# A change to a kernel

A Trainium2 kernel in Tile. Each change is traced through the code before it is run; then its result is given, and at the end why.

## The inputs

From the reference program:

~~~python
D_MODEL = 1024
BATCH = 1
SEQ = 512
DEPTH = 2
N_MIXERS = 2
N_A = (DEPTH + 1) // 2
N_B = DEPTH // 2
N_SUB = 3
D_FF = 2816
FFN_RES = 0.5
EPS = 1e-6
MLA_HEADS = 16
Q_LORA = 384
KV_LORA = 256
QK_NOPE = 64
QK_ROPE = 32
V_HEAD = 64
ROPE_THETA = 10000.0
Q_BLOCK = 128
DIL_GROUPS = ((128, 1), (512, 4), (2048, 16))
N_GROUPS = 3
DIL_HEADS = 16
DIL_HEAD_DIM = 64
DIL_BLOCK = 128
DIL_WIDTH = DIL_HEADS * DIL_HEAD_DIM
N_BUCKETS = 32
MAX_DISTANCE = 2048
kernel_name = "hybrid_mla_dilated_macaron"
_drawn_inputs = setup_inputs
def setup_inputs(seed: int = 0) -> dict:
    key = jax.random.key(seed)
    ks = jax.random.split(key, 20)
    D = D_MODEL
    nrm = lambda k, shape, fan: jax.random.normal(k, shape, jnp.float32) * fan ** -0.5
    return {
        "x": jax.random.normal(ks[0], (BATCH, SEQ, D), jnp.float32),
        "c": jax.random.normal(ks[1], (BATCH, D), jnp.float32),
        "norm_pre": 1.0 + 0.05 * jax.random.normal(ks[2], (DEPTH, N_SUB, D), jnp.float32),
        "norm_post": 1.0 + 0.05 * jax.random.normal(ks[3], (DEPTH, N_SUB, D), jnp.float32),
        "w_mod": nrm(ks[4], (DEPTH, D, N_SUB * 3 * D), D) * 0.5,
        "b_mod": 0.02 * jax.random.normal(ks[5], (DEPTH, N_SUB * 3 * D), jnp.float32),
        "ffn_w_gate": nrm(ks[6], (DEPTH, 2, D, D_FF), D),
        "ffn_w_up": nrm(ks[7], (DEPTH, 2, D, D_FF), D),
        "ffn_w_down": nrm(ks[8], (DEPTH, 2, D_FF, D), D_FF),
        "mla_w_in": nrm(ks[9], (N_A, D, Q_LORA + KV_LORA + QK_ROPE), D),
        "mla_q_norm": 1.0 + 0.05 * jax.random.normal(ks[10], (N_A, Q_LORA), jnp.float32),
        "mla_w_q_up": nrm(ks[11], (N_A, Q_LORA, MLA_HEADS * (QK_NOPE + QK_ROPE)), Q_LORA),
        "mla_kv_norm": 1.0 + 0.05 * jax.random.normal(ks[12], (N_A, KV_LORA), jnp.float32),
        "mla_w_kv_up": nrm(ks[13], (N_A, KV_LORA, MLA_HEADS * (QK_NOPE + V_HEAD)), KV_LORA),
        "mla_w_o": nrm(ks[14], (N_A, MLA_HEADS * V_HEAD, D), MLA_HEADS * V_HEAD),
        "dil_w_in": nrm(ks[15], (N_B, D, N_GROUPS * 3 * DIL_WIDTH), D),
        "dil_w_o": nrm(ks[16], (N_B, DIL_WIDTH, D), DIL_WIDTH),
        "rel_bias": 0.5 * jax.random.normal(ks[17], (N_BUCKETS, N_GROUPS * DIL_HEADS), jnp.float32),
    }
def setup_inputs(seed=0):
    import zlib
    import numpy as np
    out = dict(_drawn_inputs(seed))
    spreads = {}
    factors = {'mla_q_norm': 8.0, 'mla_kv_norm': 3.641}
    for name, (base, spread) in spreads.items():
        noise = np.random.default_rng([zlib.crc32(name.encode()), seed]).standard_normal(out[name].shape)
        drawn = base * np.exp(spread * noise) if base else spread * noise
        out[name] = __import__('jax').numpy.asarray(drawn.astype(out[name].dtype))
    for name, factor in factors.items():
        out[name] = (out[name] * factor).astype(out[name].dtype)
    return out
~~~

## The kernel

This version passes the check below. Parts that the changes do not touch are left out, as marked.

~~~python
from contextlib import ExitStack
import concourse.bass as bass
import concourse.tile as tile
from concourse import mybir
from concourse.masks import make_identity
F32 = mybir.dt.float32
F32R = mybir.dt.float32r
AF = mybir.ActivationFunctionType
ALU = mybir.AluOpType
PSUM = bass.MemoryType.PSUM
P = 128
SEQ = 512
D = 1024
# ... lines 14 to 36 stand in the diff
    def __init__(self, parts):
        self.parts = [x.rearrange("p (k c) -> p k c", c=P) for x in parts]
    def __getitem__(self, at):
        rows, k, cols = at
        return self.parts[k // 4][rows, k % 4, cols]
class Trunk:
    def __init__(self, ctx, tc, a):
        self.ctx, self.tc, self.nc, self.a = ctx, tc, tc.nc, a
        nc = tc.nc
        self.cp = ctx.enter_context(tc.tile_pool(name="const", bufs=1))
        self.ring = ctx.enter_context(tc.tile_pool(name="ring", bufs=SLOTS))
        self.sl = ctx.enter_context(tc.tile_pool(name="sl", bufs=SLICES))
# ... lines 49 to 57 stand in the diff
        small = self.cp.tile([P, 144 + 48 + 48 + 5], F32, name="small")
        nc.sync.dma_start(small, a["small"])
        self.bmod = small[:, 0:144].rearrange("p (l n k) -> p l n k", l=2, n=9)
        self.gpre = small[:, 144:192].rearrange("p (l n k) -> p l n k", l=2, n=3)
        self.gpost = small[:, 192:240].rearrange("p (l n k) -> p l n k", l=2, n=3)
        self.glat = small[:, 240:245]
        self.ident = self.cp.tile([P, P], F32, name="ident")
        make_identity(nc, self.ident)
        self.ones = self.cp.tile([P, 1], F32, name="ones")
        nc.vector.memset(self.ones, 1.0)
        self.mhalf = self.cp.tile([P, 4], F32, name="mhalf")
        nc.vector.memset(self.mhalf, -0.5)
        self.A = self.cp.tile([P, 2, 3, KT], F32, name="mA")
        self.S = self.cp.tile([P, 2, 3, KT], F32, name="mS")
        self.G = self.cp.tile([P, 2, 3, KT], F32, name="mG")
    def bank(self, tag="mm"):
        return self.ps.tile([P, SEQ], F32, tag=tag, name=tag)
    def s(self, dtype=F32):
        return self.sl.tile([P, SEQ], dtype, tag="s", name="s")
    def t(self, tag, bufs=2):
        return self.tmp.tile([P, SEQ], F32, tag=tag, name=tag, bufs=bufs)
    def load(self, src):
        n = src.shape[-1]
        raw = self.ring.tile([P, CH], F32, tag="raw", name="raw", bufs=RAW)[:, :n]
        self.nc.sync.dma_start(raw, src)
        return raw
    def weights(self, src, flat=False):
        raw = self.load(src)
        n = src.shape[-1]
        hi = self.ring.tile([P, CH], F32R, tag="whi", name="whi")[:, :n]
        lo = self.ring.tile([P, CH], F32R, tag="wlo", name="wlo")[:, :n]
        self.nc.scalar.activation(hi, raw, AF.Copy)
        for r in (slice(0, n // 2), slice(n // 2, n)):
            self.nc.vector.tensor_tensor(lo[:, r], raw[:, r], f(hi[:, r]), ALU.subtract)
        return [t if flat else t.rearrange("p (k c) -> p k c", c=P) for t in (hi, lo)]
    def weights_sliced(self, src):
        nc = self.nc
        raw = self.load(src)
        hi, lo = [self.s(F32R), self.s(F32R)], [self.s(F32R), self.s(F32R)]
        for j in range(2):
            r = raw[:, j * SEQ : (j + 1) * SEQ]
            nc.scalar.activation(hi[j], r, AF.Copy)
            nc.vector.tensor_tensor(lo[j], r, f(hi[j]), ALU.subtract)
        return [Halves(x) for x in (hi, lo)]
    def mm3(self, out, w, m, first, last):
        mm = self.nc.tensor.matmul
# ... lines 104 to 123 stand in the diff
        t = self.tmp.tile([P, 2], F32, tag="mt", name="mt", bufs=4)
        nc.vector.tensor_tensor_reduce(
            raw, raw, self.cs, 1.0, 0.0, ALU.mult, ALU.add, accum_out=t[:, 0:1]
        )
        self.mod_out(l, n, k, t, lambda out, b: nc.vector.tensor_tensor(out, t[:, 0:1], b, ALU.add))
    def mod_load(self, l, n, k):
        raw = [self.s(), self.s()]
        for j, r in enumerate(raw):
            self.nc.sync.dma_start(r, self.a["w_mod"][l, n, k][:, j * SEQ : (j + 1) * SEQ])
        return raw
    def mod_halves(self, l, n, k, raw):
        nc = self.nc
        t = self.tmp.tile([P, 2], F32, tag="mt", name="mt", bufs=4)
        for j, r in enumerate(raw):
            nc.vector.tensor_tensor_reduce(
# ... lines 139 to 143 left out
                ALU.mult,
                ALU.add,
                accum_out=t[:, j : j + 1],
            )
        self.mod_out(
# ... lines 149 to 152 left out
            lambda out, b: nc.vector.scalar_tensor_tensor(
                out, t[:, 0:1], t[:, 1:2], b, ALU.add, ALU.add
            ),
        )
    def mod_out(self, l, n, k, t, total):
        nc = self.nc
        sub, kind = divmod(n, 3)
        col = slice(k, k + 1)
        b = self.bmod[:, l, n, col]
        if kind == 0:
            total(self.S[:, l, sub, col], b)
            return
        total(t[:, 1:2], b)
        if kind == 1:
            nc.vector.scalar_tensor_tensor(
                self.A[:, l, sub, col], t[:, 1:2], 1.0, self.gpre[:, l, sub, col], ALU.add, ALU.mult
            )
        else:
            res = 1.0 if sub == 1 else 0.5
# ... lines 172 to 177 stand in the diff
                self.mod(*self.todo.pop(0))
# ... lines 179 to 184 stand in the diff
        st, first = st or self.bank("aux"), not st
        for i, s in enumerate(srcs):
            for j in range(n // P):
                self.nc.tensor.matmul(
                    st[:, j : j + 1],
                    s[:, j * P : (j + 1) * P],
                    self.ones,
                    start=first and i == 0 and j == 0,
                    stop=last and i == len(srcs) - 1,
                    skip_group_check=True,
                )
        return st
    def root(self, st, n, width):
        nc = self.nc
        nb = n // P
        with self.tc.high_priority(offset=2 * HOT):
            v = self.tmp.tile([P, 4], F32, tag="ms", name="ms")[:, :nb]
            nc.vector.tensor_scalar(v, st[:, :nb], 1.0 / width, EPS, ALU.mult, ALU.add)
            r = self.tmp.tile([P, 4], F32, tag="rs", name="rs")[:, :nb]
            nc.gpsimd.tensor_tensor(r, v, self.mhalf[:, :nb], ALU.pow)
        return r
    def spread(self, r, n):
        rb = self.bank("aux")
        for j in range(n // P):
            self.nc.tensor.matmul(
                rb[:, j * P : (j + 1) * P],
                r[:, j : j + 1].broadcast_to([P, P]),
                self.ident,
                start=True,
                stop=True,
            )
        return rb[:, :n]
    def sq(self, src, n):
        s = self.t("sq", SB)
        self.nc.scalar.activation(s[:, :n], src, AF.Square)
# ... lines 220 to 254 stand in the diff
            for m in mods:
                raws[m, k] = self.mod_load(*m, k)
# ... lines 257 to 276 stand in the diff
            banks[u] = [self.bank("mm" if 2 * u + g < 4 else "aux") for g in range(2)]
# ... lines 278 to 288 stand in the diff
            elif u:
                feed((u,), (0, 1))
        fold(2)
# ... lines 292 to 387 stand in the diff
    def gate_up_load(self, ft, sliced=False):
        t = self.t
        make = t.weights_sliced if sliced else t.weights
        self.w[ft] = [make(t.a["w_gu"][self.l, self.s, ft, g]) for g in range(2)]
    def gate_up_mm(self, ft, lo, hi, banks, ks):
# ... lines 393 to 395 left out
        for g in range(2):
            for k in ks:
                t.mm3(
# ... lines 399 to 402 left out
                    k == KT - 1,
                )
    def gate_up_out(self, ft, lo, hi, banks):
        t, nc = self.t, self.t.nc
        q = self.group(ft)
        j = ft - GROUPS[q][0]
        if q not in self.g:
            self.g[q] = [[], []]
        if j == len(self.g[q][0]):
            for x in self.g[q]:
                x.append(t.s(F32R))
# ... lines 414 to 418 left out
        nc.vector.tensor_tensor(v, s, banks[1], ALU.mult)
        nc.scalar.activation(ghi, v, AF.Copy)
        eng = nc.gpsimd if n < SEQ and ft < HEAD else nc.vector
        eng.tensor_tensor(glo, v, f(ghi), ALU.subtract)
    def head(self, ft, lo, hi):
# ... lines 424 to 462 stand in the diff
    def push(self, arg, *stages):
        self.live.append([arg, list(stages), 0])
        self.step()
    def step(self):
        for u in reversed(self.live):
            if u[2] == 0 or u[2] >= self.lag:
                u[1].pop(0)(u[0])
            u[2] += 1
        self.live = [u for u in self.live if u[1]]
    def flush(self):
        while self.live:
            self.step()
class Mixer:
# ... lines 476 to 507 stand in the diff
        nc.scalar.activation(hi, src, AF.Copy)
        nc.vector.tensor_tensor(lo, src, f(hi), ALU.subtract)
        self.o[0].append(hi)
        self.o[1].append(lo)
class Mla(Mixer):
    heads = 6
    w_o = "mla_o"
    def head(self, u, lo, hi):
        t, nc = self.t, self.t.nc
        n = hi - lo
        if lo == 0:
            if u == 0:
                self.w, self.lat, self.sq = {}, {}, {}
                self.latn = {}
                self.cos, self.sin, self.mask = [t.s() for _ in range(3)]
                for q, x in enumerate((self.cos, self.sin, self.mask)):
                    nc.sync.dma_start(x, t.a["mla_tab"][q])
            self.w[u] = t.weights(t.a["mla_in"][u])
            self.lat[u] = t.s()
        b = t.bank()[:, :n]
        for k in range(KT):
            t.mm3(
                b, [x[:, k, :] for x in self.w[u]], [x[k][:, lo:hi] for x in t.h], k == 0, k == KT - 1
            )
        lat = self.lat[u][:, lo:hi]
        if u == 2:
            t1, t2 = t.t("u", UB)[:, :n], t.t("u", UB)[:, :n]
            r, s = slice(64, 96), slice(96, 128)
            nc.vector.tensor_tensor(t1[r], b[r], self.cos[r, lo:hi], ALU.mult)
            nc.vector.tensor_tensor(t2[r], b[s], self.sin[s, lo:hi], ALU.mult)
            nc.vector.tensor_tensor(lat[r], t1[r], t2[r], ALU.add)
            return
        nc.scalar.activation(lat, b, AF.Copy)
        self.sq[u, lo] = t.sq(lat, n)
        for us, at in (((0, 1), 0), ((3, 4, 5), 2)):
            if u == us[-1]:
                self.norm(us, at, lo, hi)
    def norm(self, us, at, lo, hi):
        t, nc = self.t, self.t.nc
        n = hi - lo
        rb = t.rms([self.sq[u, lo] for u in us], n, P * len(us))
        for j, u in enumerate(us):
            if lo == 0:
                self.latn[u] = [t.s(F32R) for _ in range(2)]
            hh, hl = [x[:, lo:hi] for x in self.latn[u]]
# ... lines 553 to 593 left out
    def rope(self, g):
# ... lines 595 to 598 left out
        nc.vector.tensor_tensor(t1, b, self.cos, ALU.mult)
        nc.gpsimd.tensor_tensor(t2, t2, self.sin, ALU.mult)
        nc.vector.tensor_tensor(t1, t1, t2, ALU.add)
        for p in range(2):
            q = self.q[2 * g + p] = [t.s() for _ in range(2)]
            for e in range(2):
                r = t1[64 * p + 32 * e : 64 * p + 32 * e + 32]
                if p:
                    nc.gpsimd.tensor_scalar(q[e][64:96], r, 1.0, 0.0, ALU.mult, ALU.add)
                else:
                    nc.scalar.activation(q[e][64:96], r, AF.Copy)
    BESIDE = {
# ... lines 611 to 626 left out
        16: (("key", 2, 1),),
        17: (("query", 2, 1),),
        19: (("key", 3, 0),),
        20: (("rope", 3),),
# ... lines 631 to 639 stand in the diff
        sc = 96.0**-0.5
        if i == 0:
            self.st = t.tmp.tile([P, 4, 6], F32, tag="st", name="st", bufs=3), {}
        st, box = self.st
        q, k = self.q[c], self.k[c]
        def score(i):
            n = (i + 1) * P
            box[i] = []
            for e in range(2):
                s = t.bank()[:, :n]
                nc.tensor.matmul(s, q[e][0:96, i * P : n], k[e][0:96, :n], start=True, stop=True)
                p = (t.t("u", UB) if i % 2 else t.t("sq", SB))[:, :n]
                nm, z = st[:, i, e : e + 1], st[:, i, 2 + e : 3 + e]
                nc.vector.tensor_tensor_reduce(
                    p, s, self.mask[:, SEQ - n :], -sc, 3e38, ALU.add, ALU.min, accum_out=nm
                )
                nc.scalar.activation(p, p, AF.Exp, bias=nm, scale=-1.0, accum_out=z)
                box[i].append(p)
            r = st[:, i, 4:6]
            nc.vector.reciprocal(r, st[:, i, 2:4])
            p = box[i]
            nc.vector.tensor_scalar(p[0], p[0], r[:, 0:1], None, ALU.mult)
            nc.scalar.activation(p[1], p[1], AF.Copy, scale=r[:, 1:2])
        def turn(i):
            n = (i + 1) * P
            tag = "gg" if i % 2 else "silu"
            ps = [t.bank("aux")]
            ys = [t.t(tag)]
            if i < 2:
                ps.append(ps[0][:, n:])
                ys.append(ys[0][:, n:])
            else:
                ps.append(t.bank("aux"))
                ys.append(t.t(tag))
            for e in range(2):
                for j in range(i + 1):
                    r = slice(j * P, (j + 1) * P)
                    nc.tensor.transpose(ps[e][:, r], box[i][e][:, r], t.ident)
            if i < 2:
                nc.vector.tensor_copy(ys[0][:, : 2 * n], ps[0][:, : 2 * n])
            else:
                nc.scalar.activation(ys[0][:, :n], ps[0][:, :n], AF.Copy)
                nc.vector.tensor_copy(ys[1][:, :n], ps[1][:, :n])
            box[i] = ys
        def weigh(i):
            if i == 0:
                box["o"] = t.bank("aux")
# ... lines 687 to 694 left out
                        stop=i == j == 3,
                        skip_group_check=True,
                    )
            if i == 3:
# ... lines 699 to 704 stand in the diff
        self.rope(0)
        self.query(0, 0)
        self.value(0, 0)
        self.value(1, 0)
        for c in range(8):
            for i in range(4):
# ... lines 711 to 723 stand in the diff
    BLOCKS = (
        (0, ((0, 384, 128, 0), (1, 256, 256, 0))),
        (0, ((2, 128, 256, 0), (3, 0, 256, 0))),
        (1, tuple((j, j * P, P, 256) for j in range(4))),
        (2, tuple((j, j * P, P, 384) for j in range(4))),
    )
    def tables(self):
        t, nc = self.t, self.t.nc
        self.tv = t.dram.tile([3, 16, 384], F32, name="tv")
        hot = [t.s() for _ in range(3)]
# ... lines 734 to 736 left out
        for g in range(3):
            nc.sync.dma_start(hot[g][0:33, 0:384], t.a["dil_hot"][g])
            b = t.bank("aux")
# ... lines 740 to 745 left out
    def bias_of(self, h):
# ... lines 747 to 749 left out
        def put(dst, g, cols):
            v = self.tv[g, h]
            rows = dst.shape[0]
            src = bass.AP(tensor=v.tensor, offset=v.offset, ap=[[1, rows], [1, cols]])
            nc.sync.dma_start(dst, src)
# ... lines 755 to 767 left out
    def back(ap):
        step, n = ap.ap[-1]
# ... lines 770 to 786 left out
    def tile(self, p, u, lo, hi):
        t, nc = self.t, self.t.nc
        g, kind = divmod(u, 3)
        n = hi - lo
        if lo == 0:
            self.wt = getattr(self, "wt", {})
            self.wt[p, u] = t.weights(t.a["dil_in"][p, u])
            self.qkv[p, u] = t.s()
        w = self.wt[p, u]
        b = t.bank()[:, :n]
        for k in range(KT):
            t.mm3(b, [x[:, k, :] for x in w], [x[k][:, lo:hi] for x in t.h], k == 0, k == KT - 1)
        dst = self.qkv[p, u]
        runs = (SEQ, P, 32)[g]
        part = runs * n // SEQ
        at = runs * lo // SEQ
        if kind:
            at = runs - at - part
        for q in range(1 if g < 2 else 4):
            if g == 0:
                out, src = dst[:, at : at + part], b
            elif g == 1:
                out = dst.rearrange("p (r l) -> p r l", r=4)[:, :, at : at + part]
                src = self.order(b, 1)
            else:
                out = self.split(dst, 2)[:, q, :, at : at + part]
                src = self.order(b, 2)[:, q]
            if kind:
                src = self.back(src)
            nc.scalar.activation(out, src, AF.Copy)
        turn, self.later = self.later, None
        if turn:
            turn()
        if kind == 2:
            def turn():
                x = t.bank("aux")
                for j in range(4):
                    r = slice(j * P, (j + 1) * P)
                    nc.tensor.transpose(x[:, r], dst[:, r], t.ident)
                v = self.qkv[p, u] = t.s()
                nc.vector.tensor_copy(v, x)
            self.later = turn
    def scores(self, p, u):
        t, nc = self.t, self.t.nc
        if u == 0:
            self.pairs.pop(p - 2, None)
            self.pairs[p] = {
                "bias": [self.bias_of(2 * p + e) for e in range(2)],
                "m": t.tmp.tile([P, 3, 4, 2], F32, tag="dm", name="dm", bufs=2),
                "z": t.tmp.tile([P, 3, 4, 2], F32, tag="dz", name="dz", bufs=2),
                "y": {},
            }
        pair = self.pairs[p]
# ... lines 840 to 843 left out
        at = 0
        for i, k0, n, b0 in blocks:
            for e in range(2):
                rows = slice(64 * e, 64 * e + 64)
# ... lines 848 to 855 left out
        for e in range(2):
            pair["y"][u, e] = y[e]
            at = 0
            for i, k0, n, b0 in blocks:
                c = slice(at, at + n)
                nc.vector.tensor_tensor_reduce(
# ... lines 862 to 868 left out
                    accum_out=pair["m"][:, g, i, e : e + 1],
# ... lines 870 to 898 left out
    def exps(self, p):
        nc = self.t.nc
        pair = self.pairs[p]
        for u, (g, blocks) in enumerate(self.BLOCKS):
            for e in range(2):
                y = pair["y"][u, e]
                at = 0
                for i, k0, n, b0 in blocks:
                    c = y[:, at : at + n]
                    one = slice(e, e + 1)
                    nc.scalar.activation(
# ... lines 910 to 912 left out
                        bias=pair["top"][:, g, i, one],
                        scale=-1.0,
                        accum_out=pair["z"][:, g, i, one],
# ... lines 916 to 935 left out
    TURNS = (
# ... lines 937 to 941 left out
    def turn(self, p, step):
        t, nc = self.t, self.t.nc
        _, tag, pieces, _ = self.TURNS[step]
        y = self.pairs[p]["y"]
        out = self.pairs[p][step] = []
        for e in range(2):
            x = t.t(tag)
            if pieces is None:
                nc.vector.transpose(x, y[3, e])
            else:
                b = t.bank("aux")
                for c, (u, j) in enumerate(pieces):
                    nc.tensor.transpose(
                        b[:, c * P : (c + 1) * P], y[u, e][:, j * P : (j + 1) * P], t.ident
                    )
                n = len(pieces) * P
                nc.vector.tensor_copy(x[:, :n], b[:, :n])
            out.append(x)
    def weigh(self, p, step):
        t, nc = self.t, self.t.nc
        g, _, _, products = self.TURNS[step]
        pair = self.pairs[p]
        if step == 0:
            pair["acc"] = t.bank("aux")
        v = self.qkv[p, 3 * g + 2]
        for nth, (kt, c0, n, at) in enumerate(products):
            for e in range(2):
                rows = slice(64 * e, 64 * e + 64)
                out, rhs = pair["acc"][rows], pair[step][e][:, c0 : c0 + n]
                if g == 0:
                    out = out[:, at : at + n]
                elif g == 1:
                    out = self.order(out, 1)[:, at]
                else:
                    out = self.order(out, 2)[:, at]
                    rhs = rhs.rearrange("p (a l) -> p a l", a=4)
                nc.tensor.matmul(
# ... lines 979 to 981 left out
                    start=step == nth == 0,
                    stop=step == nth == 3,
                    skip_group_check=True,
                )
        if step == 3:
            x = t.s()
            nc.vector.tensor_tensor(x, pair["acc"], pair["r"], ALU.mult)
            self.of.append(x)
    def mix(self, p, step):
        if step < 4:
            self.turn(p, step)
        if step:
# ... lines 994 to 999 stand in the diff
            self.tile(0, u, 0, SEQ)
        for p in range(7):
            for n, u in enumerate(self.ORDER):
                if n < 4:
# ... lines 1004 to 1013 left out
        self.later()
        self.scores(7, 1)
        self.mix(6, 3)
        self.scores(7, 2)
        self.mix(6, 4)
        self.scores(7, 3)
# ... lines 1020 to 1033 stand in the diff
        subs = [{"ffn": Ffn, "mla": Mla, "dil": Dil}[kind](t, l, i) for kind, l, i in plan]
        first = subs[0]
        t.todo = [
            (s.l, 3 * s.i + n, k)
            for s in subs
            for n in ((2,) if s is first else range(3))
            for k in range(KT)
        ]
        t.start(first)
        for s, nxt in zip(subs, subs[1:] + [None]):
            s.rest()
            t.transition(s, nxt)
def bucket(dist):
    import numpy as np
    if dist < 16:
        return dist
    r = np.log(np.float32(dist) / np.float32(16)) / np.float32(np.log(2048 / 16)) * np.float32(16)
    return min(16 + int(np.int32(np.float32(r))), 31)
def layout(i):
    import numpy as np
# ... lines 1054 to 1060 stand in the diff
        np.concatenate(
            [cols(g[k]) for k in ("b_mod", "norm_pre", "norm_post", "mla_kv_norm", "mla_q_norm")],
            axis=1,
        )
    )
    out["c"] = c(g["c"])
    out["w_mod"] = c(g["w_mod"].transpose(0, 2, 1).reshape(2, 9, KT, P, D))
    gu = np.stack([g["ffn_w_gate"], g["ffn_w_up"]], axis=2)
# ... lines 1069 to 1077 stand in the diff
    w = np.concatenate([w[:, 384:640], kr, ks, kr, ks, w[:, :384]], axis=1)
    def tiles(w):
        k, n = w.shape[0] // P, w.shape[1] // P
        return c(w.reshape(k, P, n, P).transpose(2, 1, 0, 3)).reshape(n, P, k * P)
    out["mla_in"] = tiles(w)
    kv = g["mla_w_kv_up"][0].reshape(256, 16, 128)
    q = g["mla_w_q_up"][0].reshape(384, 16, 96)
    kn = tiles(kv[:, :, :64].reshape(256, 1024)).reshape(4, 2, P, 256)
    qn = tiles(q[:, :, :64].reshape(384, 1024)).reshape(4, 2, P, 384)
    qr = tiles(q[:, :, 64:].reshape(384, 512))
# ... lines 1088 to 1094 stand in the diff
    ang = ang.astype(np.float64)
    cos = np.tile(np.cos(ang), (8, 1))
    sin = np.tile(np.concatenate([-np.sin(ang), np.sin(ang)]), (4, 1))
    mask = np.zeros((P, SEQ))
    mask[:, SEQ - P :] = np.where(np.arange(P)[None, :] <= np.arange(P)[:, None], 0.0, -1e30)
# ... lines 1100 to 1106 stand in the diff
    for q, (dil, top, most) in enumerate(((1, 127, 128), (4, 127, 127), (16, 31, 31))):
        for rel in range(most + 1):
            hot[q, bucket(rel * dil), top + rel] = 8.0
            hot[q, 32, top + rel] = 0.0
# ... lines 1111 to 1113 left out
def kernel(**inputs):
    import numpy as np
    import concourse.bacc as bacc
    from concourse.bass_utils import run_bass_kernel_spmd
    arrays = layout(inputs)
    nc = bacc.Bacc("TRN2", target_bir_lowering=False, num_devices=1)
    a = {
# ... lines 1121 to 1129 stand in the diff
~~~

## The check

Each version is built for the chip and then run in the instruction-level simulator with its race detector on. The run must end, and the outputs must be finite and agree with the reference within bounds. A version can fail by a data race, a semaphore race, a deadlock, NaN or inf, wrong values, a read of memory that it has not written, or a refusal by the build. The simulator fills memory that was never written with NaN and refuses most reads of bytes that still belong to an earlier tile. Tile gives a tile its slot at its first write; tiles of one tag take their slots in the order in which the code first writes them, while other ready work may be reordered; a deadlock over slots is found when the kernel is built.

## Change 1, to the kernel above

~~~diff
--- before.py
+++ after.py
@@ -14,23 +14,24 @@
 KT = D // P
 D_FF = 2816
 FT = D_FF // P
-GROUPS = ((0, 8), (8, 7), (15, 7))
+GROUPS = ((0, 5), (5, 6), (11, 5), (16, 6))
 EPS = 1e-6
+PART = 3
 CH = 1024
 RAW = 5
 PUMP = 1
 SLICES = 44
 SLOTS = 6
-TAIL = 6
 KQ = 2
 UB = 4
 SB = 4
 HOT = 400
 HEAD = 3
-SUMS = (5, 2, 1)
-SPARE = (3, 5, 6, 7)
+SPARE = (1, 3, 5, 7)
+TURN = 26
 START = 4
 HT = SEQ // 2
+TT = SEQ // P
 def f(ap):
     return ap.bitcast(F32)
 class Halves:
@@ -49,9 +50,12 @@
         self.tmp = ctx.enter_context(tc.tile_pool(name="tmp", bufs=2))
         self.ps = ctx.enter_context(tc.tile_pool(name="ps", bufs=4, space=PSUM))
         self.dram = ctx.enter_context(tc.tile_pool(name="dr", bufs=1, space=bass.MemoryType.DRAM))
-        self.side, self.due = None, 0
+        self.due = []
         self.todo = []
-        self.x = self.cp.tile([P, KT, SEQ], F32, name="x")
+        self.rows = {}
+        self.x = self.cp.tile([P, TT, D], F32, name="x")
+        for i in range(TT):
+            nc.sync.dma_start(self.x[:, i], a["x"][i])
         self.cs = self.cp.tile([P, D], F32, name="cs")
         nc.sync.dma_start(self.cs, a["c"].broadcast_to([P, D]))
         nc.scalar.activation(self.cs, self.cs, AF.Silu)
@@ -104,20 +108,14 @@
         mm(out, w[0], m[0], start=first, stop=False)
         mm(out, w[0], m[1], start=False, stop=False)
         mm(out, w[1], m[0], start=False, stop=last)
-        self.turn_side()
-    def begin(self, steps):
-        self.side = steps
-        self.due = next(steps)
-    def turn_side(self):
-        self.due -= 1
-        if self.side and self.due <= 0:
-            self.due = next(self.side, 0)
-            if not self.due:
-                self.side = None
-    def finish(self):
-        for _ in self.side or ():
-            pass
-        self.side = None
+        self.count(out.shape[-1] // HT)
+    def after(self, n, step):
+        self.due.append([n, step])
+    def count(self, n):
+        for d in self.due:
+            d[0] -= n
+        while self.due and self.due[0][0] <= 0:
+            self.due.pop(0)[1]()
     def mod(self, l, n, k):
         nc = self.nc
         raw = self.load(self.a["w_mod"][l, n, k])
@@ -172,6 +170,9 @@
             nc.vector.scalar_tensor_tensor(
                 self.G[:, l, sub, col], t[:, 1:2], res, self.gpost[:, l, sub, col], ALU.mult, ALU.mult
             )
+            if k == KT - 1:
+                row = self.rows[l, sub] = self.dram.tile([D], F32, name=f"row{l}{sub}")
+                nc.sync.dma_start(row.rearrange("(k p) -> p k", p=P), self.G[:, l, sub])
     def pump(self, n=1):
         for _ in range(n):
             if self.todo:
@@ -179,6 +180,13 @@
     def settle(self, sub):
         while any((l, n // 3) == (sub.l, sub.i) for l, n, k in self.todo):
             self.pump()
+    def gates(self, sub):
+        while (sub.l, sub.i) not in self.rows:
+            self.pump()
+        self.gb = self.tmp.tile([P, D], F32, tag="gb", name="gb", bufs=1)
+        self.nc.sync.dma_start(
+            self.gb, self.rows[sub.l, sub.i].rearrange("(o n) -> o n", o=1).broadcast_to([P, D])
+        )
     def rms(self, srcs, n, width):
         return self.spread(self.root(self.sums(srcs, n), n, width), n)
     def sums(self, srcs, n, st=None, last=True):
@@ -220,35 +228,41 @@
         return s[:, :n]
     def new_h(self):
         self.h = [[self.s(F32R) for k in range(KT)] for p in range(2)]
-    def modulate(self, l, sub, k, lo, hi, rb, later=False, spare=False):
+    def scale(self, sub, k):
+        return [m[:, sub.l, sub.i, k : k + 1] for m in (self.A, self.S)]
+    def modulate(self, sub, k, lo, hi, src, spare=False):
         nc = self.nc
+        a, b = self.scale(sub, k)
         u = self.t("u", UB)[:, : hi - lo]
-        sh = self.S[:, l, sub, k : k + 1]
-        nc.vector.scalar_tensor_tensor(
-            u, self.x[:, k, lo:hi], self.A[:, l, sub, k : k + 1], rb, ALU.mult, ALU.mult
-        )
-        hh = self.h[0][k][:, lo:hi]
-        nc.scalar.activation(hh, u, AF.Identity, bias=sh)
+        hh, hl = [x[k][:, lo:hi] for x in self.h]
+        nc.scalar.activation(hh, src, AF.Identity, bias=b, scale=a)
         if spare:
-            nc.scalar.activation(u, u, AF.Identity, bias=sh)
-            nc.gpsimd.tensor_tensor(self.h[1][k][:, lo:hi], u, f(hh), ALU.subtract)
-            return None
-        def low():
-            nc.vector.scalar_tensor_tensor(
-                self.h[1][k][:, lo:hi], u, sh, f(hh), ALU.add, ALU.subtract
-            )
-        return low if later else low()
+            nc.scalar.activation(u, src, AF.Identity, bias=b, scale=a)
+            nc.gpsimd.tensor_tensor(hl, u, f(hh), ALU.subtract)
+        else:
+            nc.vector.tensor_scalar(u, src, a, b, ALU.mult, ALU.add)
+            nc.vector.tensor_tensor(hl, u, f(hh), ALU.subtract)
+    def square(self, src, junk, total):
+        self.nc.scalar.activation(junk, src, AF.Square, scale=D**-0.5, accum_out=total)
+    def scale_of(self, ss):
+        nc = self.nc
+        with self.tc.high_priority(offset=2 * HOT):
+            v = self.tmp.tile([P, 2], F32, tag="mv", name="mv", bufs=4)
+            nc.vector.scalar_tensor_tensor(v[:, 0:1], ss[:, 0:1], EPS, ss[:, 1:2], ALU.add, ALU.add)
+            nc.gpsimd.tensor_tensor(v[:, 1:2], v[:, 0:1], self.mhalf[:, 0:1], ALU.pow)
+        return v[:, 1:2]
+    def pair(self):
+        return self.tmp.tile([P, 2], F32, tag="ss", name="ss", bufs=6)
+    def normal(self, i, out):
+        nc = self.nc
+        ss = self.pair()
+        for d in range(2):
+            self.square(self.x[:, i, d * SEQ : (d + 1) * SEQ], out[d], ss[:, d : d + 1])
+        r = self.scale_of(ss)
+        for d in range(2):
+            nc.scalar.activation(out[d], self.x[:, i, d * SEQ : (d + 1) * SEQ], AF.Copy, scale=r)
     def start(self, sub):
         nc = self.nc
-        acc = None
-        for k in range(0, KT, 2):
-            nc.sync.dma_start(self.x[:, k : k + 2, :], self.a["x"][:, k : k + 2, :])
-            for q in (k, k + 1):
-                s = self.sq(self.x[:, q, :], SEQ)
-                if acc is None:
-                    acc = s
-                else:
-                    nc.vector.tensor_tensor(acc, acc, s, ALU.add)
         mods = [(sub.l, 3 * sub.i + n) for n in (0, 1)]
         raws = {}
         def fetch(k):
@@ -257,20 +271,31 @@
         def fold(k):
             for m in mods:
                 self.mod_halves(*m, k, raws.pop((m, k)))
-        def turn(k):
-            low.append(self.modulate(sub.l, sub.i, k, 0, SEQ, rb, True))
         def feed(us, ks):
             for u in us:
                 sub.gate_up_mm(u, 0, SEQ, banks[u], ks)
-        low = []
         self.first = sub
         fetch(0)
         fetch(1)
-        fold(0)
-        rb = self.s()
-        nc.scalar.activation(rb, self.rms([acc], SEQ, D), AF.Copy)
-        fold(1)
+        xt = [self.bank("mm" if k < 4 else "aux") for k in range(KT)]
+        for i in range(TT):
+            t = [self.s(), self.s()]
+            self.normal(i, t)
+            for k in range(KT):
+                nc.tensor.transpose(
+                    xt[k][:, i * P : (i + 1) * P], t[k // 4][:, k % 4 * P :][:, :P], self.ident
+                )
+            if i < 2:
+                fold(i)
         self.new_h()
+        for k in range(2):
+            self.modulate(sub, k, 0, SEQ, xt[k])
+        for k in range(2, KT):
+            src, xt[k] = xt[k], self.s()
+            if k % 2:
+                nc.vector.tensor_copy(xt[k], src)
+            else:
+                nc.scalar.activation(xt[k], src, AF.Copy)
         units = range(START)
         banks = {}
         for u in units:
@@ -278,11 +303,7 @@
         for u in units:
             if u == START - 1:
                 fetch(2)
-            if u < 2:
-                turn(u)
             sub.gate_up_load(u, u >= SLOTS // 2)
-            if u < 2:
-                low[u]()
             if u == 1:
                 feed((0, 1), (0,))
                 feed((0, 1), (1,))
@@ -292,96 +313,72 @@
         for k in range(2, KT):
             if k + 1 < KT:
                 fetch(k + 1)
-            turn(k)
-            low[k]()
+            self.modulate(sub, k, 0, SEQ, xt[k])
             if k + 1 < KT:
                 fold(k + 1)
             feed(units, (k,))
         for u in units:
             sub.gate_up_out(u, 0, SEQ, banks[u])
-    def post_step(self, l, sub, k, lo, hi, rb, eng):
+    def new_y(self):
+        self.y = [[self.s(), self.s()] for _ in range(TT)]
+    def y_part(self, i, d, b, first):
         nc = self.nc
-        yk = self.y[k][:, lo:hi]
-        nc.vector.scalar_tensor_tensor(
-            yk, yk, self.G[:, l, sub, k : k + 1], rb, ALU.mult, ALU.mult
-        )
-        eng.tensor_tensor(self.x[:, k, lo:hi], self.x[:, k, lo:hi], yk, ALU.add)
-    def y_done(self, k, lo, hi):
-        nc = self.nc
-        n = hi - lo
-        yk = self.y[k][:, lo:hi]
-        if k == 0:
-            self.yacc = self.t("acc")
-            nc.scalar.activation(self.yacc, yk, AF.Square)
-        elif k < KT - 1:
-            acc = self.yacc[:, lo:hi]
-            nc.gpsimd.tensor_tensor(acc, acc, self.sq(yk, n), ALU.add)
-        else:
-            self.ysq = [self.yacc[:, lo:hi], self.sq(yk, n)]
+        with self.tc.high_priority(offset=HOT):
+            y = self.y[i][d]
+            if first:
+                nc.scalar.activation(y, b, AF.Copy)
+            else:
+                nc.vector.tensor_tensor(y, b, y, ALU.add)
+    def y_done(self, i, d):
+        with self.tc.high_priority(offset=HOT):
+            if d == 0:
+                self.ss = self.pair()
+            self.square(self.y[i][d], self.t("sq", SB), self.ss[:, d : d + 1])
     def transition(self, sub, nxt):
-        tail = range(KT - TAIL, KT)
         for u in (sub, nxt):
             if u:
                 self.settle(u)
         if nxt:
             self.new_h()
-        for lo in (0, HT):
-            for k in tail:
-                sub.out_unit(k, lo, lo + HT)
-            self.finish()
-            self.begin(self.half(sub, nxt, lo, lo + HT))
+        for i in range(TT):
+            sub.tail(i)
+            self.tile_done(nxt, i)
+            if nxt and i % 2:
+                self.after(TURN, lambda i=i: self.turn(nxt, i - 1))
         if nxt:
             for lo in (0, HT):
                 for u in range(nxt.heads):
                     nxt.head(u, lo, lo + HT)
-                self.finish()
-        self.finish()
-    AHEAD = {"y": (2, 3), "y root": 5, "x": (14, 5, 4), "x root": 5}
-    def half(self, sub, nxt, lo, hi):
+        self.count(4 * TURN)
+    def tile_done(self, nxt, i):
         nc = self.nc
-        n = hi - lo
-        l, i = sub.l, sub.i
-        ysq = self.ysq
-        st = None
-        for q, ahead in enumerate(self.AHEAD["y"]):
-            yield ahead
-            st = self.sums(ysq[q : q + 1], n, st, q == 1)
-        r = self.root(st, n, D)
-        yield self.AHEAD["y root"]
-        rb = self.spread(r, n)
-        if not nxt:
-            for k in range(KT):
-                self.post_step(l, i, k, lo, hi, rb, nc.gpsimd if k in (0, 2, 4) else nc.vector)
-                nc.sync.dma_start(self.a["out"][:, k, lo:hi], self.x[:, k, lo:hi])
-            return
-        accs = []
-        k = 0
-        for m in SUMS:
-            acc = None
-            for _ in range(m):
-                self.post_step(l, i, k, lo, hi, rb, nc.vector)
-                s = self.t("sq", SB)[:, :n]
-                nc.scalar.activation(s, self.x[:, k, lo:hi], AF.Square)
-                if acc is None:
-                    acc = s
-                else:
-                    nc.gpsimd.tensor_tensor(acc, acc, s, ALU.add)
-                k += 1
-            accs.append(acc)
-        st = None
-        for q, (acc, ahead) in enumerate(zip(accs, self.AHEAD["x"])):
-            yield ahead
-            st = self.sums([acc], n, st, q == len(accs) - 1)
-        r = self.root(st, n, D)
-        yield self.AHEAD["x root"]
-        rb = self.spread(r, n)
-        for k in range(KT):
-            self.modulate(nxt.l, nxt.i, k, lo, hi, rb, spare=k in SPARE)
+        r = self.scale_of(self.ss)
+        for d in range(2):
+            y, c = self.y[i][d], slice(d * SEQ, (d + 1) * SEQ)
+            nc.vector.scalar_tensor_tensor(y, y, r, self.gb[:, c], ALU.mult, ALU.mult)
+            nc.vector.tensor_tensor(self.x[:, i, c], self.x[:, i, c], y, ALU.add)
+            if not nxt:
+                nc.sync.dma_start(self.a["out"][i][:, c], self.x[:, i, c])
+        if nxt:
+            self.normal(i, self.y[i])
+    def turn(self, nxt, i):
+        lo = i * P
+        for q in range(KT // 2):
+            b = self.bank("aux")
+            for k in (2 * q, 2 * q + 1):
+                for e in range(2):
+                    self.nc.tensor.transpose(
+                        b[:, k % 2 * HT + e * P :][:, :P],
+                        self.y[i + e][k // 4][:, k % 4 * P :][:, :P],
+                        self.ident,
+                    )
+            for k in (2 * q, 2 * q + 1):
+                self.modulate(nxt, k, lo, lo + HT, b[:, k % 2 * HT :][:, :HT], k in SPARE)
 class Ffn:
     heads = HEAD
     def __init__(self, t, l, i):
         self.t, self.l, self.i, self.s = t, l, i, 0 if i == 0 else 1
-        self.w = {}
+        self.w, self.wd = {}, {}
         self.g = {}
     def group(self, ft):
         return max(q for q, (at, n) in enumerate(GROUPS) if at <= ft)
@@ -424,39 +421,45 @@
         banks = [self.t.bank()[:, : hi - lo] for g in range(2)]
         self.gate_up_mm(ft, lo, hi, banks, range(KT))
         self.gate_up_out(ft, lo, hi, banks)
-    def down(self, q, k, lo, hi):
-        t, nc = self.t, self.t.nc
+    def down(self, q, i, d):
+        t = self.t
         at, m = GROUPS[q]
-        if (q, k) not in self.w:
-            self.w[q, k] = t.weights(t.a["w_down"][self.l, self.s, k][:, at * P : (at + m) * P])
-        w = self.w[q, k]
-        b = t.bank()[:, : hi - lo]
+        if q not in self.wd:
+            self.wd[q] = [
+                t.weights(t.a["w_down"][self.l, self.s, at + j], flat=True) for j in range(m)
+            ]
+            if q == 0:
+                t.new_y()
+        b = t.bank()
         for j in range(m):
-            t.mm3(b, [x[:, j, :] for x in w], [x[j][:, lo:hi] for x in self.g[q]], j == 0, j == m - 1)
-        if q == 0 and k == 0:
-            t.y = [t.s() for _ in range(KT)]
-        yk = t.y[k][:, lo:hi]
-        with t.tc.high_priority(offset=HOT):
-            if q == 0:
-                nc.scalar.activation(yk, b, AF.Copy)
-            else:
-                nc.vector.tensor_tensor(yk, b, yk, ALU.add)
-            if q == len(GROUPS) - 1:
-                t.y_done(k, lo, hi)
-    def out_unit(self, k, lo, hi):
-        self.down(len(GROUPS) - 1, k, lo, hi)
+            t.mm3(
+                b,
+                [x[j][:, i * P : (i + 1) * P] for x in self.g[q]],
+                [x[:, d * SEQ : (d + 1) * SEQ] for x in self.wd[q][j]],
+                j == 0,
+                j == m - 1,
+            )
+        t.y_part(i, d, b, q == 0)
+    def tail(self, i):
+        for d in range(2):
+            self.down(len(GROUPS) - 1, i, d)
+            self.t.y_done(i, d)
     def rest(self):
         t = self.t
+        last = len(GROUPS) - 1
         for q, (at, n) in enumerate(GROUPS):
+            if q == last - 1:
+                t.gates(self)
             for ft in range(max(at, START if t.first is self else HEAD), at + n):
                 self.head(ft, 0, SEQ)
                 t.pump(PUMP)
-            for k in range(KT if q < len(GROUPS) - 1 else KT - TAIL):
-                self.down(q, k, 0, SEQ)
-                if t.first is self:
-                    t.pump(2)
-                elif q < len(GROUPS) - 1:
-                    t.pump(1)
+            for i in range(TT if q < last else 0):
+                for d in range(2):
+                    self.down(q, i, d)
+                    if t.first is self:
+                        t.pump(2 - d)
+                    elif d or q == 0:
+                        t.pump(1)
 class Pipe:
     def __init__(self, lag):
         self.lag, self.live = lag, []
@@ -476,32 +479,40 @@
     def __init__(self, t, l, i):
         self.t, self.l, self.i = t, l, i
         self.wo = {}
-        self.out = {}
         self.o = [[], []]
-    def out_unit(self, k, lo, hi):
-        self.out_part(k, lo, hi, range(KT))
-    def out_part(self, k, lo, hi, js):
-        t, nc = self.t, self.t.nc
-        if k not in self.wo:
-            self.wo[k] = t.weights(t.a[self.w_o][k])
-        if 0 in js:
-            self.out[k] = t.bank()[:, : hi - lo]
-        b = self.out[k]
+    def products(self, b, i, d, js):
+        t = self.t
         for j in js:
+            if j not in self.wo:
+                self.wo[j] = t.weights(t.a[self.w_o][j], flat=True)
             t.mm3(
                 b,
-                [x[:, j, :] for x in self.wo[k]],
-                [x[j][:, lo:hi] for x in self.o],
-                j == 0,
-                j == KT - 1,
+                [x[j][:, i * P : (i + 1) * P] for x in self.o],
+                [x[:, d * SEQ : (d + 1) * SEQ] for x in self.wo[j]],
+                j in (0, PART),
+                j in (PART - 1, KT - 1),
             )
-        if KT - 1 not in js:
-            return
-        if k == 0:
-            t.y = [t.s() for _ in range(KT)]
-        with t.tc.high_priority(offset=HOT):
-            nc.scalar.activation(t.y[k][:, lo:hi], b, AF.Copy)
-            t.y_done(k, lo, hi)
+    def part(self, n):
+        i, d = divmod(n, 2)
+        if n == 0:
+            self.t.new_y()
+        b = self.t.bank()
+        self.products(b, i, d, range(PART))
+        self.t.y_part(i, d, b, True)
+    def tail(self, i):
+        t = self.t
+        b = [None, None]
+        for d in range(2):
+            b[d] = t.bank()
+            self.products(b[d], i, d, range(PART, KT - (i == 0)))
+            if i:
+                t.y_part(i, d, b[d], False)
+                t.y_done(i, d)
+        if i == 0:
+            for d in range(2):
+                self.products(b[d], i, d, (KT - 1,))
+                t.y_part(i, d, b[d], False)
+                t.y_done(i, d)
     def put_o(self, src):
         t, nc = self.t, self.t.nc
         hi, lo = t.s(F32R), t.s(F32R)
@@ -631,9 +642,9 @@
         21: (("query", 3, 0),),
         23: (("key", 3, 1),),
         24: (("query", 3, 1),),
-        28: (("out_part", 0, 0, SEQ, range(0, 3)),),
-        29: (("out_part", 0, 0, SEQ, range(3, 5)),),
-        30: (("out_part", 0, 0, SEQ, range(5, 6)),),
+        28: (("part", 0),),
+        29: (("part", 1),),
+        30: (("part", 2),),
     }
     def attend(self, c, i, pipe):
         t, nc = self.t, self.t.nc
@@ -699,6 +710,7 @@
                 self.put_o(box["o"])
         pipe.push(i, score, turn, weigh)
     def rest(self):
+        self.t.gates(self)
         self.wv, self.wqk, self.v, self.q, self.k = [], {}, {}, {}, {}
         pipe = Pipe(2)
         self.key(0, 0)
@@ -711,13 +723,11 @@
                 self.attend(c, i, pipe)
                 for name, *args in self.BESIDE.get(4 * c + i, ()):
                     getattr(self, name)(*args)
-        ks = range(KT - TAIL)
-        for k in ks:
+        for ns in ((3, 4, 5), (6, 7)):
             pipe.step()
-            self.out_part(k, 0, SEQ, range(0 if k else 6, KT - 1))
+            for n in ns:
+                self.part(n)
         pipe.flush()
-        for k in ks:
-            self.out_part(k, 0, SEQ, range(KT - 1, KT))
 class Dil(Mixer):
     heads = 6
     w_o = "dil_o"
@@ -994,6 +1004,7 @@
             self.weigh(p, step - 1)
     def rest(self):
         t = self.t
+        t.gates(self)
         self.of = []
         self.tables()
         for u in self.ORDER[6:]:
@@ -1020,14 +1031,13 @@
         for x in self.of:
             self.put_o(x)
         self.exps(7)
-        ks = range(KT - TAIL)
-        for k in ks:
-            self.out_part(k, 0, SEQ, range(KT - 1))
+        for n in range(6):
+            self.part(n)
         for step in range(5):
             self.mix(7, step)
+            if step in (1, 2):
+                self.part(5 + step)
         self.put_o(self.of[-1])
-        for k in ks:
-            self.out_part(k, 0, SEQ, range(KT - 1, KT))
 def build(tc, a, plan):
     with ExitStack() as ctx:
         t = Trunk(ctx, tc, a)
@@ -1054,7 +1064,7 @@
     c = np.ascontiguousarray
     g = {k: np.asarray(v) for k, v in i.items()}
     out = {}
-    out["x"] = c(g["x"][0].T.reshape(KT, P, SEQ).transpose(1, 0, 2))
+    out["x"] = c(g["x"][0].reshape(TT, P, D))
     def cols(v):
         return v.reshape(-1, P).T
     out["small"] = c(
@@ -1069,9 +1079,7 @@
     out["w_gu"] = c(gu.reshape(2, 2, 2, KT, P, FT, P).transpose(0, 1, 5, 2, 4, 3, 6)).reshape(
         2, 2, FT, 2, P, CH
     )
-    out["w_down"] = c(
-        g["ffn_w_down"].reshape(2, 2, FT, P, KT, P).transpose(0, 1, 4, 3, 2, 5)
-    ).reshape(2, 2, KT, P, D_FF)
+    out["w_down"] = c(g["ffn_w_down"].reshape(2, 2, FT, P, D))
     w = g["mla_w_in"][0]
     kr = w[:, 640:672]
     ks = np.concatenate([kr[:, 16:], kr[:, :16]], axis=1)
@@ -1088,7 +1096,7 @@
     out["mla_qk0"] = c(np.concatenate([kn[:, 0], kn[:, 1], qr], axis=2))
     out["mla_qk1"] = c(np.concatenate([qn[:, 0], qn[:, 1]], axis=2))
     out["mla_v"] = c(kv[:, :, 64:].reshape(2, P, 1024))
-    out["mla_o"] = tiles(g["mla_w_o"][0])
+    out["mla_o"] = c(g["mla_w_o"][0].reshape(KT, P, D))
     ang = np.arange(SEQ, dtype=np.float32)[None, :] * (
         np.float32(10000.0) ** (-np.arange(16, dtype=np.float32) / np.float32(16))
     )[:, None]
@@ -1100,7 +1108,7 @@
     out["mla_tab"] = np.stack([cos, sin, mask]).astype(np.float32)
     w = g["dil_w_in"][0].reshape(1024, 3, 3, 8, 128).transpose(0, 3, 1, 2, 4).reshape(1024, 9216)
     out["dil_in"] = tiles(w).reshape(8, 9, P, CH)
-    out["dil_o"] = tiles(g["dil_w_o"][0])
+    out["dil_o"] = c(g["dil_w_o"][0].reshape(KT, P, D))
     out["rel_bias"] = c(g["rel_bias"])
     hot = np.zeros((3, 33, 384), np.float32)
     hot[:, 32, :] = -1e30
@@ -1121,9 +1129,9 @@
         n: nc.dram_tensor(n, v.shape, mybir.dt.from_np(v.dtype), kind="ExternalInput").ap()
         for n, v in arrays.items()
     }
-    a["out"] = nc.dram_tensor("out", (P, KT, SEQ), F32, kind="ExternalOutput").ap()
+    a["out"] = nc.dram_tensor("out", (TT, P, D), F32, kind="ExternalOutput").ap()
     with tile.TileContext(nc) as tc:
         build(tc, a, PLAN)
     r = run_bass_kernel_spmd(nc, [arrays], core_ids=[0])
     o = np.asarray(r.results[0]["out"])
-    return np.ascontiguousarray(o.transpose(1, 0, 2).reshape(D, SEQ).T)[None]
+    return np.ascontiguousarray(o.reshape(1, SEQ, D))
~~~

### Trace

1. The diff in order.
 - Constants: `GROUPS` becomes (0,5),(5,6),(11,5),(16,6); `PART`, `TURN` and `TT` are new.
 - `self.x` becomes [P,4,1024], token-major.
 - `side` gives way to the `due` list.
 - DRAM rows and the `gb` tile are added.
 - `modulate` is rewritten, and `square`, `scale_of`, `pair` and `normal` are new.
 - `start` uses eight `xt` banks.
 - `y` becomes 4x2 `s` tiles.
 - `transition`, `tile_done` and `turn` change.
 - `Ffn.down` and `Mixer.products/part/tail` use tokens as the stationary operand.
 - The layouts of x, w_down, mla_o, dil_o and out change.

2. Input and output layout. `out["x"]` is (4,P,D), and `self.x[:, i]` takes `a["x"][i]`, so token i*128+p sits in partition p. The output is written by `a["out"][i][:, c]` and read back by `reshape(1, SEQ, D)`. These match. `w_down[l,s,at+j]` is [P,1024] with row (at+j)*128+p, and `mla_o`/`dil_o` row j*128+p matches the rows of `o[j]`.

3. Products. `mm3(b, [g hi/lo [P,128]], [w hi/lo [P,512]])` writes [128 tokens, 512], one full bank, and the hi·hi, hi·lo and lo·hi terms remain. Can the mixer flags go wrong? `part` has j=0 start and j=2 stop; `tail` has j=3 start and j=7 stop. For i=0 the tail runs 3..6 on two separate banks and then 7 on each. Each group stays alone in its bank.

4. Who writes `y` first? In Ffn, group 0 calls `new_y` and copies with `first` true; later groups add. In MLA, parts 0,1,2 run at 28..30, then 3,4,5 and 6,7. In Dil, parts 0..5 are followed by 5+1 and 5+2. All eight exist before `tail` adds. `o[0..2]` are appended before the parts.

5. Norm arithmetic. `square` uses scale D^-0.5, so each `accum_out` is half of the mean square. `v = (ss0+EPS)+ss1` is then raised to -0.5 on GpSimd from SBUF. `normal` squares into `out[d]` as junk and then overwrites it with x*r. `tile_done` computes (y*r)*gb and adds it to x. The gate carries `res` and `gpost` already.

6. The gate row. `row` is written at `k == KT - 1` from `G[:, l, sub]` through "(k p) -> p k", so element k*128+p is G[p,k]. Could an earlier k be missing? `todo` lists k ascending for every n, so all eight columns are written earlier. Only kind 2 reaches that branch. The DRAM side is one descriptor per element, 1024 in all, far below 65,535. The names `row{l}{sub}` differ; the constant pool relies on distinct names in the same style. The Trainium skill does not say whether a one-dimensional DRAM tile is accepted, which leaves some doubt.

7. Does `gates` loop for ever? For the first sub, its n=2 entries lead `todo`, so pumping reaches k=7. For later subs `settle(nxt)` has already made the row. `gb` has bufs=1; its previous readers are the earlier `tile_done` calls, before the next `gates`.

8. `start` and PSUM. `xt` takes 4 "mm" and 4 "aux" banks, all eight. Transposes fill four 128-column slices each. `banks[u]` then wants all eight again. `modulate` of k=0,1 and the six copies precede the feeds, and fold(0), fold(1) precede those. The banks come free without needing any later matmul. For k=2..7 A and S come from fold(2) or `fold(k + 1)` one trip earlier.

9. Slots of `s` in `start`: h 16, xt 6, sliced weights 8, mod halves at most 8, total 38 of 44. Ffn middle: h 16 + y 8 + g 12 = 36; the previous group's g frees by earlier downs. Transition from a mixer: o 16 + y 8 + next h 16 = 40. Dil at part(0): o 14, new y growing to 8, v 3 and a few more, under 44. Nothing here holds a slot whose release comes after the waiting write.

10. Ring slots. `wd[q]` holds at most 6, equal to `SLOTS`; the next heads load after the last tail. Mixer: wo[0..2] plus wo[3..7] is 8, but parts end before tails, so wo[6] and wo[7] reuse freed slots. The ring's first writes follow that order.

11. Timing of `turn`. `count` adds 2 per 512-wide product. After tile 1, Ffn tails count 24 each: `turn(0)` fires in tail 3 (48 ≥ 26). Mixer tails count 20 each: 40 ≥ 26. `turn(2)` is queued after tile 3; heads at lo=0 count 16 x 3 or 8 x 6 = 48, so it fires before lo=HT. Both h halves are thus written before their reads. Does a late binding break the lambda? `i=i` closes it. A turn fired inside an accumulation group writes "aux", while the group is in "mm".

12. `turn` itself: for k in a pair, columns k%2*256 + e*128, read back as 256 wide, from `y[i+e]` already normalised. ScalarE and VectorE both read that bank; the Trainium skill's PSUM page calls such overlap a collision, and Tile serialises same-bank accesses of different engines within a tensor. `modulate` takes A and B as [P,1] scalars on both engines, which is legal, and the GpSimd branch reads only SBUF `u` and `hh`.

13. Space in bytes per partition. Const 22,624; ring 20,480+49,152; `s` 90,112; `u`, `sq`, `gg`, `silu` 24,576; small tags about 928; in all 207,872. Before, `acc` added 4,096; now `gb` adds 4,096, with `mv` and `ss` 320 more, giving 212,288 of about 212,800. Hidden small tags such as `top` may take a few hundred. The growth is 320 bytes over a version that fits; it is tight, not shown to overflow. A hidden user of `acc` would change this, but none is printed.

14. Weighing. No printed line yields a wrong value, an unordered access or a slot cycle. The riskiest new access is the gate row through DRAM into `gb`, closed by the `k == KT - 1` write and the `while (sub.l, sub.i) not in self.rows` pump. The remaining risk is space or an operand check at build. The forecast is that the version passes.

Verdict before the run: it passes the check (chance of passing: 77 in 100).

### Result

The version passed the check. It also gave the right result on a Trainium2 chip.

## Why change 1 passed

A near version deadlocked:

~~~text
DeadlockException: Deadlock detected!
Tile aux_3266 (needed by I-3267, InstMatmult from kernel.py::196) is waiting for a slot of tag 'aux' (without tag= or offset=, a tile's tag is its name) of pool 'ps' (bufs=4); all of that tag's slots are held by aux_3197, aux_3198, aux_3199, aux_3200.
Tile whi_3728 (needed by I-3730, InstActivation from kernel.py::93) is waiting for a slot of tag 'whi' (without tag= or offset=, a tile's tag is its name) of pool 'ring' (bufs=6); all of that tag's slots are held by whi_3184, whi_3232, whi_3292, whi_3330, whi_3406, whi_3442.
[cut]
~~~

From that version to this one:

~~~diff
--- before.py
+++ after.py
@@ -344,6 +344,6 @@
             sub.tail(i)
             self.tile_done(nxt, i)
-            if nxt:
-                self.after(TURN, lambda i=i: self.turn(nxt, i))
+            if nxt and i % 2:
+                self.after(TURN, lambda i=i: self.turn(nxt, i - 1))
         if nxt:
             for lo in (0, HT):
@@ -363,18 +363,16 @@
             self.normal(i, self.y[i])
     def turn(self, nxt, i):
-        at = i % 2
-        if at == 0:
-            self.xt = [self.bank("aux") for _ in range(4)]
-        for k in range(KT):
-            self.nc.tensor.transpose(
-                self.xt[k // 2][:, k % 2 * HT + at * P :][:, :P],
-                self.y[i][k // 4][:, k % 4 * P :][:, :P],
-                self.ident,
-            )
-        if at:
-            lo = (i - 1) * P
-            for k in range(KT):
-                src = self.xt[k // 2][:, k % 2 * HT :][:, :HT]
-                self.modulate(nxt, k, lo, lo + HT, src, k in SPARE)
+        lo = i * P
+        for q in range(KT // 2):
+            b = self.bank("aux")
+            for k in (2 * q, 2 * q + 1):
+                for e in range(2):
+                    self.nc.tensor.transpose(
+                        b[:, k % 2 * HT + e * P :][:, :P],
+                        self.y[i + e][k // 4][:, k % 4 * P :][:, :P],
+                        self.ident,
+                    )
+            for k in (2 * q, 2 * q + 1):
+                self.modulate(nxt, k, lo, lo + HT, b[:, k % 2 * HT :][:, :HT], k in SPARE)
 class Ffn:
     heads = HEAD
~~~

The weakest place is PSUM tag `aux`, four slots, shared by `turn` and by `sums` and `spread`. The passing `turn` takes `b = self.bank("aux")`, does its four transposes and issues both `modulate` calls before asking for the next bank. No `aux` bank stays open when it returns.

The near version took four banks at even `i` and read them only in the odd turn, queued separately. On the way into Mla, the last tile's tail counts 24, so `turn(2)` fires two products into head 0. `turn(3)` needs 26, so it fires in head 3. Head 1 meanwhile reaches `norm`, whose `sums` wants a fifth bank.

The message matches: aux_3197 to aux_3200 lie between whi_3184 and whi_3232 (likely weights 0 and 1). aux_3266, an InstMatmult, comes before whi_3292. Why `turn(3)` could not be scheduled first is likely first-write order on a tag such as `u`, since its `modulate` calls come after `norm`; part of `norm` is left out.

The deciding rule, slots given at first write and in code order within a tag, comes from the stated check and the message, not from a skill page.

The trace in hindsight. Step 11 came nearest: its counts of 24, 20 and 48 are right, but it asked only whether `turn` clashes with "mm", never who else wants `aux` between turns. Step 14 therefore named the gate row as riskiest and missed the bank lifetime. Step 5 is false at "each `accum_out` is half of the mean square": each is one 512-column half's sum of squares over 1024, and only the two together give the mean. Step 9 left out Mla's tables, `lat` and `latn` beside the new h and y. The recounted total in step 13 is 212,288 bytes, as written, with hidden tags guessed. The pass settles the doubts about space and the one-dimensional DRAM tile.

To carry over. When work is deferred by a counter into other code, list every tile it leaves open between its parts and check whether the code in between needs a slot of the same tag; here, finishing each `aux` bank inside one call keeps `norm` supplied.
